# A change to a kernel

A Trainium2 kernel in Tile. Each change is traced through the code before it is run; then its result is given, and at the end why.

## The inputs

From the reference program:

~~~python
D_MODEL = 2048
BATCH = 1
SEQ = 256
DEPTH = 2
RMS_EPS = 1e-6
Q_BLOCK = 128
SSD_HEADS = 32
SSD_HEAD_DIM = 64
SSD_WIDTH = SSD_HEADS * SSD_HEAD_DIM
SSD_GROUPS = 4
SSD_STATE = 128
SSD_CONV = 4
SSD_CHUNK = 128
SSD_CONV_CH = SSD_WIDTH + 2 * SSD_GROUPS * SSD_STATE
MLA_HEADS = 16
MLA_Q_RANK = 512
MLA_KV_RANK = 512
MLA_NOPE = 128
MLA_ROPE = 64
MLA_V = 128
MLA_WIDTH = MLA_HEADS * MLA_V
ROPE_THETA = 10000.0
SB_HEADS = 16
SB_HEAD_DIM = 128
SB_WIDTH = SB_HEADS * SB_HEAD_DIM
FFN_HIDDEN = -(-(8 * D_MODEL) // (3 * 256)) * 256
IN_SPLITS = (SSD_WIDTH, SSD_CONV_CH, SSD_HEADS, MLA_Q_RANK, MLA_KV_RANK, MLA_ROPE)
IN_WIDTH = sum(IN_SPLITS)
IN_OFFSETS = tuple(int(v) for v in np.cumsum(IN_SPLITS)[:-1])
MIX_WIDTH = SSD_WIDTH + MLA_WIDTH
N_EVEN = (DEPTH + 1) // 2
N_ODD = DEPTH // 2
kernel_name = 'hybrid_ssd_mla_stickbreaking_block'
_drawn_inputs = setup_inputs
def setup_inputs(seed: int = 0) -> dict:
    key = jax.random.key(seed)
    ks = jax.random.split(key, 24)
    f32 = jnp.float32
    def dense(k, shape, fan_in):
        return jax.random.normal(k, shape, f32) * fan_in ** -0.5
    def gain(k, shape):
        return 1.0 + 0.02 * jax.random.normal(k, shape, f32)
    dt0 = jnp.exp(jax.random.uniform(ks[6], (N_EVEN, SSD_HEADS), f32, math.log(1e-3), math.log(1e-1)))
    return {
        'x': jax.random.normal(ks[0], (BATCH, SEQ, D_MODEL), f32),
        'mix_norm': gain(ks[1], (DEPTH, D_MODEL)),
        'ffn_norm': gain(ks[2], (DEPTH, D_MODEL)),
        'w_in': dense(ks[3], (N_EVEN, D_MODEL, IN_WIDTH), D_MODEL),
        'conv_w': dense(ks[4], (N_EVEN, SSD_CONV, SSD_CONV_CH), SSD_CONV),
        'conv_b': 0.02 * jax.random.normal(ks[5], (N_EVEN, SSD_CONV_CH), f32),
        'dt_bias': dt0 + jnp.log(-jnp.expm1(-dt0)),
        'a_log': jnp.log(jax.random.uniform(ks[7], (N_EVEN, SSD_HEADS), f32, 1.0, 16.0)),
        'd_skip': gain(ks[8], (N_EVEN, SSD_HEADS)),
        'ssd_norm': gain(ks[9], (N_EVEN, SSD_WIDTH)),
        'q_norm': gain(ks[10], (N_EVEN, MLA_Q_RANK)),
        'kv_norm': gain(ks[11], (N_EVEN, MLA_KV_RANK)),
        'w_uq': dense(ks[12], (N_EVEN, MLA_Q_RANK, MLA_HEADS * (MLA_NOPE + MLA_ROPE)), MLA_Q_RANK),
        'w_ukv': dense(ks[13], (N_EVEN, MLA_KV_RANK, MLA_HEADS * (MLA_NOPE + MLA_V)), MLA_KV_RANK),
        'w_out_even': dense(ks[14], (N_EVEN, MIX_WIDTH, D_MODEL), MIX_WIDTH),
        'w_qkv': dense(ks[15], (N_ODD, D_MODEL, 3 * SB_WIDTH), D_MODEL),
        'w_out_odd': dense(ks[16], (N_ODD, SB_WIDTH, D_MODEL), SB_WIDTH),
        'w_gate': dense(ks[17], (DEPTH, D_MODEL, FFN_HIDDEN), D_MODEL),
        'w_up': dense(ks[18], (DEPTH, D_MODEL, FFN_HIDDEN), D_MODEL),
        'w_down': dense(ks[19], (DEPTH, FFN_HIDDEN, D_MODEL), FFN_HIDDEN),
        'final_norm': gain(ks[20], (D_MODEL,)),
    }
def setup_inputs(seed=0):
    import zlib
    import numpy as np
    out = dict(_drawn_inputs(seed))
    spreads = {}
    factors = {'ffn_norm': 3.23,
     'conv_b': 2.815,
     'd_skip': 26.902,
     'ssd_norm': 17.462,
     'q_norm': 8.0,
     'kv_norm': 8.0,
     'final_norm': 8.228}
    for name, (base, spread) in spreads.items():
        noise = np.random.default_rng([zlib.crc32(name.encode()), seed]).standard_normal(out[name].shape)
        drawn = base * np.exp(spread * noise) if base else spread * noise
        out[name] = jnp.asarray(drawn.astype(out[name].dtype))
    for name, factor in factors.items():
        out[name] = (out[name] * factor).astype(out[name].dtype)
    return out
~~~

## The kernel

This version passes the check below. Parts that the changes do not touch are left out, as marked.

~~~python
from contextlib import ExitStack, contextmanager, nullcontext
import concourse.bass as bass
import concourse.tile as tile
from concourse import mybir
from concourse.masks import make_identity
from concourse._compat import with_exitstack
F32 = mybir.dt.float32
F32R = mybir.dt.float32r
BF16 = mybir.dt.bfloat16
AF = mybir.ActivationFunctionType
ALU = mybir.AluOpType
AX = mybir.AxisListType
P = 128
D = 2048
KD = D // P
S = 256
EPS = 1e-6
SSD_W = 2048
HID = 5632
HT = HID // P
OFF_Z, OFF_XBC, OFF_DT, OFF_CQ, OFF_CKV, OFF_KR = 0, 2048, 5120, 5152, 5664, 6176
NEG = -1.0e30
class Slot:
    def __init__(self, raw, part):
        self.raw, self.part, self.last, self.readers = raw, part, None, []
        self.left = self.time = 0
# ... lines 27 to 32 stand in the diff
        ec = ctx.enter_context
        self.cp = ec(tc.tile_pool(name="const", bufs=1))
# ... lines 35 to 41 stand in the diff
        self.banks = ["acc0", "acc1", "acc2", "acc3"]
        self.n = self.parts = 0
        self.cast = None
        self.pressing = []
        self.now, self.clock, self.tasks = 0, 0, []
        self.wprio = 100000
        tc.cur_priority = 10000000
    @contextmanager
    def priority(self, at):
        keep, self.tc.cur_priority = self.tc.cur_priority, at
        yield
        self.tc.cur_priority = keep
    @contextmanager
    def urgent(self):
        traced = self.nc.cur_bb.bb.instructions
        keep, self.tc.cur_priority = self.tc.cur_priority, self.URGENT
        last = traced[-1]
        yield
        self.tc.cur_priority = keep
# ... lines 61 to 63 left out
    def after_urgent(self):
        order = ExitStack()
        for part, ins in self.pressing:
            if part <= self.parts - len(self.slots["wh"]):
                order.enter_context(self.tc.issue_after(ins))
        self.pressing = [p for p in self.pressing if p[0] > self.parts - len(self.slots["wh"])]
        return order
    def spawn(self, gen, rank=None):
        t = {"gen": gen, "wake": self.now, "done": False, "rank": rank or self.tc.cur_priority}
        self.tasks.append(t)
        self.advance(t)
        return t
    def advance(self, t):
        try:
            with self.priority(t["rank"]):
# ... lines 79 to 87 left out
        ready = [t for t in self.tasks if t["wake"] <= self.now]
        for t in ready[:2]:
            if not t["done"]:
                self.advance(t)
    HIGH, LOW, SUMS = 4, 6, 2
# ... lines 93 to 99 stand in the diff
            at = lambda name, shape, dt, o=0: nc.alloc_sbuf_tensor_at(name, shape, dt, offset=base + 8192 * k + o)
            part = at(f"{tag}{k}", [P, 4, 512], F32R).ap()
            raw = None if tag == "wh" else at(f"{tag}{k}", [P, 4, 512], F32).ap()
            self.slots[tag].append(Slot(raw, part))
        at = lambda name, shape, q=0: nc.alloc_sbuf_tensor_at(
            name, shape, F32, offset=base + 8192 * n + 2048 * q).ap()
        self.more_high = [self.slots["wh"].pop()]
        x = lambda j, name, dt: nc.alloc_sbuf_tensor_at(
# ... lines 108 to 113 stand in the diff
            lent = lambda dt: nc.alloc_sbuf_tensor_at(
                f"lent{k}", [P, 4, 512], dt, offset=base + 8192 * (n + k)).ap()
            self.lent.append(Slot(lent(F32), lent(F32R)))
        self.spare = [at(f"spare{q}", [P, 512], q) for q in range(8)]
    def wsum(self):
        return self.wtile("wsum")
    def wtile(self, tag="w"):
        slot = min((s for s in self.slots[tag] if s.left == 0), key=lambda s: s.time)
        slot.readers, slot.left = [], -1
# ... lines 123 to 128 left out
    def overwrite(self, slot, ins, kind=mybir.DependencyClass.NoSync):
# ... lines 130 to 132 left out
    def high(self):
        slot = self.slots["wh"].pop(0)
        self.slots["wh"].append(slot)
# ... lines 136 to 139 left out
    def s2(self, shape, dt=F32):
        return self.ap.tile([P, *shape], dt, name=self.nm("s2"), tag="s2")
    def small(self, shape, tag, dt=F32, bufs=2):
        return self.sp.tile(shape, dt, name=self.nm(tag), tag=tag, bufs=bufs)
    def acc(self, shape):
        b = self.banks.pop(0)
        self.banks.append(b)
        return self.pacc.tile([P, *shape], F32, name=self.nm("acc"), tag=b, bufs=1)
    def tr(self, shape):
        return self.ptr.tile([P, *shape], F32, name=self.nm("tr"), tag="tr")
    def at(self, shape):
        return self.ptr.tile([P, *shape], F32, name=self.nm("at"), tag="tr")
# ... lines 152 to 189 left out
        self.rope = c([P, 2, 2, 32], "rope")
# ... lines 191 to 198 left out
        self.ident = c([P, P], "ident")
# ... lines 200 to 220 left out
        self.vm, self.va, self.vb = c([P, 32], "vm"), c([P, 56], "va"), c([P, 120], "vb")
        self.g_mix = (self.vm[:, 0:16], self.vm[:, 16:32])
        self.g_ffn = (self.va[:, 0:16], self.va[:, 16:32])
        self.g_ssd, self.g_q, self.g_kv = self.va[:, 32:48], self.va[:, 48:52], self.va[:, 52:56]
# ... lines 225 to 231 left out
    def vectors(self, rows, v):
        m = rows.shape[0]
        pt = self.tr([m])
        self.nc.tensor.transpose(pt, rows, self.ident[:m, :m])
        self.nc.vector.tensor_copy(v, pt)
    def rstd(self, ssq, n):
# ... lines 238 to 254 left out
    def square_sum(self, src, col):
        junk = self.s2([512])
        self.nc.scalar.activation(junk[:, :src.shape[-1]], src, AF.Square, accum_out=col)
    def split(self, hi, lo, src, weight=False):
# ... lines 259 to 265 left out
        return nc.vector.tensor_tensor(lo, src, hi.bitcast(F32), op=ALU.subtract).ins
    def transpose(self, out, src):
        if src.dtype == F32R:
            self.nc.tensor.transpose(out.bitcast(F32R), src, self.ident_r)
        else:
            self.nc.tensor.transpose(out, src, self.ident)
    def transpose_split(self, src, res, g=None, wait=3, rank=None):
        for k2 in range(2):
            yield wait if k2 == 0 else 1
            pt = self.tr([2, S])
            for k in range(2):
                for t in range(2):
                    self.transpose(pt[:, k, t * P:(t + 1) * P], src(t, 2 * k2 + k))
            if rank == 99600:
                self.rouse(1)
            hi, lo = self.s2([2, S], F32R), self.s2([2, S], F32R)
            if g is None:
                with self.urgent() if rank == self.URGENT else self.priority(rank or self.tc.cur_priority):
                    self.split(hi, lo, pt)
            else:
                with self.urgent() if rank == self.URGENT else self.priority(rank or self.tc.cur_priority):
                    gk = [g[:, kk:kk + 1] for kk in (2 * k2, 2 * k2 + 1)]
                    for k in range(2):
                        act = self.nc.scalar.activation(hi[:, k], pt[:, k], AF.Copy, scale=gk[k])
                    for k in range(2):
                        dve = self.nc.vector.scalar_tensor_tensor(lo[:, k], pt[:, k], gk[k], hi[:, k].bitcast(F32),
                                                                  op0=ALU.mult, op1=ALU.subtract)
                self.lo = dve.ins
                if rank and rank >= 99000 and k2 == 0:
                    self.first = [act.ins, dve.ins]
            res.append((hi, lo))
    def transpose_plain(self, src, res, wait=4):
        for k2 in range(2):
            yield wait if k2 == 0 else 1
# ... lines 300 to 313 stand in the diff
                else:
                    self.nc.scalar.activation(o, ps[t], func, scale=scale[:, t:t + 1])
            res.append(o)
        return res
    def load_split(self, view, nk, n):
        nc = self.nc
        for k0 in range(0, nk, 4):
# ... lines 321 to 323 left out
            with self.priority(self.wprio):
                self.wprio += 1000
                slot = self.wtile()
                w, wl = slot.raw, slot.part
                with self.priority(2 if begin else self.tc.cur_priority):
                    self.filled(slot, *[(nc.scalar if begin and n == 0 else nc.sync).dma_start(dst, src).ins
                                        for n, (dst, src) in enumerate(view(w, k0, k1))])
                self.parts += 1
                order = self.after_urgent()
                for ins in self.first if self.wprio <= 105000 else ():
                    order.enter_context(self.tc.issue_after(ins))
                wh, slot.left = self.high(), 2 * (k1 - k0)
# ... lines 336 to 339 left out
                for k in range(k0, k1):
                    res.append((wh[:, k - k0, :n], wl[:, k - k0, :n], slot))
                order.close()
            yield from res
    @staticmethod
    def cols(wd, c0, n=512, r0=0, first=False):
        def view(w, k0, k1):
            for k, step in ((0, 1), (1, 1), (2, 2)) if first and k0 == 0 else ((k0, k1 - k0),):
                yield (w[:, k - k0:k - k0 + step, :n],
                       wd[r0 + k * P:r0 + (k + step) * P, c0:c0 + n].rearrange("(k p) n -> p k n", p=P))
        return view
    def project(self, xT, view, nk, n=512, done=None, stagger=0):
        nc = self.nc
        ps = [self.acc([n]) for _ in range(2)]
        def unit(k, t, hi, lo, wh, wl, slot):
            ts = slice(t * P, (t + 1) * P)
            nc.tensor.matmul(ps[t], hi[:, ts], wh, start=k == 0, stop=False)
            self.clock += 1
            slot.used(nc.tensor.matmul(ps[t], hi[:, ts], wl, start=False, stop=False), self.clock)
            nc.tensor.matmul(ps[t], lo[:, ts], wh, start=False, stop=k == nk - 1)
        held = []
        for k, w in enumerate(self.load_split(view, nk, n)):
            ops = (*xT(k), *w)
            unit(k, 0, *ops)
            if k < nk - stagger:
                unit(k, 1, *ops)
            else:
                held.append((k, ops))
            self.tick()
        if done:
            done(0, ps[0])
        for k, ops in held:
            unit(k, 1, *ops)
        if done:
            done(1, ps[1])
        return ps
    def operand_tile(self, st, k, t):
        return tuple(o[:, t * P:(t + 1) * P] for o in self.pairs(st["xT"])(k))
    def pairs(self, blocks):
        def get(k):
            task, res = blocks[k // 4]
            self.join(task)
            hi, lo = res[k % 4 // 2]
            return hi[:, k % 2], lo[:, k % 2]
        return get
    def project_T(self, xT, view):
        nc, res = self.nc, []
        w = list(self.load_split(view, 4, 512))
        for h in range(4):
            hs = slice(h * P, (h + 1) * P)
            if h % 2 == 0:
                ps = self.acc([2, S])
# ... lines 392 to 406 left out
    def norm_block(self, st, j, g, wait=2, rank=None, blocks=False, spill=None, pause=2):
        res = []
        x = (self.xres if rank and rank < 100000 else self.xwords)[j]
        def gen():
            yield from self.transpose_split(
                lambda t, k: x[:, t, k * P:(k + 1) * P], res, g[:, 4 * j:4 * j + 4], wait, rank)
# ... lines 413 to 426 left out
    def operand_sums(self, st):
        sub = lambda o, p, q: self.nc.vector.tensor_tensor(o, p, q, op=ALU.subtract)
        add = lambda o, p, q: self.nc.vector.tensor_tensor(o, p, q, op=ALU.add)
        s1, s2, s3, s4 = ([self.s2([4, P])] * 2 for _ in range(4))
        at = lambda s, k: s[0][:, 2 * k:2 * k + 2]
        for task, _ in st["xT"][:2]:
            self.join(task)
        raw = {}
# ... lines 435 to 446 left out
        for n, a in ((5, s1), (6, s2), (7, s3), (3, s4)):
            yield 1
            hi, lo = self.s2([4, P], F32R), self.s2([4, P], F32R)
# ... lines 450 to 452 left out
    def more_sums(self, st):
# ... lines 454 to 458 left out
        for j, (hi, lo) in enumerate(st["xT"][2][1]):
# ... lines 460 to 464 left out
        s1, s2, s3, s4 = s12[:, :2], s12[:, 2:], s34[:, :2], s34[:, 2:]
# ... lines 466 to 469 left out
        for s in (s12, s34):
            yield 1
            hi, lo = self.s2([4, P], F32R), self.s2([4, P], F32R)
# ... lines 473 to 482 left out
    def norm_end(self, st, n=D):
# ... lines 484 to 491 left out
    def add_tile(self, t, c, j, scale=None):
# ... lines 493 to 501 left out
    def project_residual(self, st, view, scale=None, done=None, held=()):
        nc = self.nc
        def add(n):
            def take(t, c, s):
                if "residual" in st:
                    for task, _ in st["xT"]:
                        self.join(task)
                    self.join(st["residual"])
                nc.vector.tensor_tensor(s, c, s, op=ALU.add)
                self.add_tile(t, s, n, scale() if scale else None)
# ... lines 512 to 518 left out
    URGENT = 50000
    def operand(self):
        return {"xT": [], "A": {}, "S": [], "N": []}
    def operand_block(self, st, j, src, g, then=None, wait=1):
        nc = self.nc
        def gen():
            res = []
            for t in range(2):
                yield 2 if t == 0 else 1
                pt = self.tr([4, P])
# ... lines 529 to 537 left out
            yield wait
            self.operand_ready(st, j, res, 1)
        st["xT"].append((self.spawn(gen()), None))
    def operand_ready(self, st, j, res, pace=0):
# ... lines 542 to 552 left out
        def gen():
# ... lines 554 to 561 left out
            for n, a in enumerate((a11, a12, a22, s1, s2, a21, s4)):
                yield pace
                hi, lo = self.s2([4, P], F32R), self.s2([4, P], F32R)
                with paced():
                    self.split(hi, lo, a)
                st["S"].append((hi, lo))
        if pace:
            st["paced"] = self.spawn(gen())
# ... lines 570 to 572 left out
    def wload(self, view, k0):
        w = self.wtile()
        with self.priority(self.wprio):
            self.wprio += 100
            self.filled(w, *[self.nc.sync.dma_start(dst, src).ins for dst, src in view(w.raw, k0, k0 + 4)])
        return w
    def wsplit(self, w, uses, n=4, *kind, after=None):
        wh, wl = self.high()[:, :n], w.part[:, :n]
        self.parts += 1
        with self.priority(self.wprio), self.after_urgent(), self.tc.issue_after(after) if after else nullcontext():
            self.wprio += 100
            self.last_split = self.split(wh, wl, w.raw[:, :n], True)
        self.overwrite(w, self.last_split, *kind)
        w.left = uses
        return wh, wl, w
    def wsub(self, o, p, q, so=None, sp=None, sq=None, after=None):
        half = lambda w, n: w.raw if n is None else w.raw[:, 2 * n:2 * n + 2]
        with self.priority(self.wprio), self.tc.issue_after(after) if after else nullcontext():
            self.wprio += 100
            ins = self.nc.vector.tensor_tensor(half(o, so), half(p, sp), half(q, sq), op=ALU.subtract).ins
        for w in (p, q):
            w.readers.append(ins)
        if not o.readers:
            self.filled(o, ins)
    HALF = ("M1", "M5", "c0", "M3", "M6", "M2", "M4", "M7", "c2", "c1", "c3")
    MORE = ("M1", "M5", "c2", "t1", "t2", "t4", "n0", "n2", "n4", "M3", "M6", "M2", "t3", "M4", "n1", "M7", "n3", "c3")
    LATE = ("M1", "M5", "M3", "M6", "M2", "M7", "M4", "c0", "c1", "c2", "c3")
    def pair(self, st, va, vb, left, right, order=HALF, after=lambda m: None):
        nc = self.nc
        raw = {}
        def load(*ms):
            for m in ms:
                v = (va, vb)[int(m[2]) - 1 if m[0] == "b" else int(m[1]) % 2]
                raw[m] = self.wload(v, 4 * int(m[1]) - 4 if m[0] == "b" else 8 + int(m[1]) // 2 * 4)
        load("b11", "b12", "b22")
        b11, b12, b22 = (raw[m] for m in ("b11", "b12", "b22"))
        src = {"M1": b11, "M3": b22, "M7": b12}
        t1, t2 = self.wsum(), self.wsum()
        src["M5"], src["M6"] = t1, t2
        more = "n0" in order
# ... lines 613 to 618 left out
        if more and "more" in st:
            self.join(st["more"])
        z, p3, p2, p4 = self.banks
        self.banks = [p2, p4, z, p3]
        ps = {n: self.pacc.tile([P, 512], F32, name=self.nm("acc"), tag=b, bufs=1)
              for n, b in (("z", z), ("p3", p3), ("p2", p2), ("p4", p4))}
        todo = {"z": 7, "p3": 5, "p2": 3, "p4": 3} if more else {"z": 5, "p3": 4, "p2": 3, "p4": 3}
        started, kept = set(), {}
        def mm(b, x, y, stop=False):
            m = nc.tensor.matmul(ps[b], x, y, start=b not in started, stop=stop, skip_group_check=True)
            started.add(b)
            return m
        def add(b, x, w, keep=None):
            wh, wl, slot = w
            n = len(x)
            for k, (hi, lo) in enumerate(x):
                mm(b, hi, wh[:, k])
                mm(b, lo, wh[:, k])
                if k == 1 and n > 2:
                    self.tick()
            for k, (hi, lo) in enumerate(x):
                self.clock += 1
                slot.used(mm(b, hi, wl[:, k], stop=k == n - 1), self.clock)
            self.tick()
            todo[b] -= 1
            if keep:
                with self.urgent():
                    o = kept[keep] = self.s2([512])
                    copied = nc.scalar.copy(o, ps[b]).ins
                    if keep == "M5":
                        self.kept = copied
            with self.urgent():
                for c, q, take, t in (("p2", "M1", left, 0), ("p4", "M7", left, 1), ("z", "M5", right, 1),
                                      ("p3", "M6", right, 0)):
                    if todo[c] == 0 and q in kept:
                        todo[c] = -1
                        take(t, ps[c], kept[q])
        bank = {"M1": "z", "M6": "z", "M7": "z", "M5": "p3", "M3": "p3", "M2": "p2", "M4": "p4"}
        place = {"M1": 0, "M2": 1, "M4": 2, "M5": 3, "M6": 4, "M7": 5, "M3": 6}
        if "plain" in st:
            place.update(M5=0, M6=1, M7=2, M3=3)
        def ops(m):
            if "plain" in st and m in ("M1", "M2", "M4"):
                return [self.operand_tile(st, k + 4 * (m != "M1"), m == "M4") for k in range(4)]
            return [tuple(o[:, k] for o in st["S"][place[m]]) for k in range(4)]
        keeps = [m for m in ("M1", "M5", "M6", "M7") if not more or m in ("M6", "M7")]
        def more_ops(m):
            if m in ("M1", "M2", "M4"):
                return [self.operand_tile(st, k + 8 + 2 * (m != "M1"), m == "M4") for k in range(2)]
            n = (5, 6, 7, 3).index(int(m[1]))
            return [tuple(o[:, n % 2 * 2 + k] for o in st["N"][n // 2]) for k in range(2)]
        def halves(w, *ms):
            wh, wl, slot = w
            for n, part in enumerate(ms):
                if part is None:
                    continue
                m, keep = part
                at = slice(2 * n, 2 * n + 2)
                add(bank[m], more_ops(m), (wh[:, at], wl[:, at], slot), keep and m)
        for m in order:
            if m == "t1":
                src["n2"] = self.wsum()
                self.wsub(src["n2"], raw["c1"], raw["c0"], 0, 0, 0)
                continue
            if m == "t2":
                self.wsub(src["n2"], raw["c1"], src["n2"], 1, 1, 0)
# ... lines 685 to 716 left out
            if m == "M6":
# ... lines 718 to 720 left out
                self.wsub(src["M4"], b21, t2, after=after(m))
            if m[0] == "c":
                load(m)
                src[m] = raw[m]
            w = self.wsplit(src[m], 8 if m[0] == "c" else 4, after=self.kept if order is self.LATE and m == "M2" else None)
# ... lines 726 to 740 left out
    def lend(self):
        for slot, tag in zip(self.lent, ("wsum", "w")):
            slot.time = self.clock
            self.slots[tag].append(slot)
    def ffn(self, layer, st, gain_next):
        nc, i = self.nc, self.i
        wg, wu, wd = i["w_gate"][layer], i["w_up"][layer], i["w_down"][layer]
        rstd = None
        h = [None, None]
        def left(t, c, s):
            nonlocal rstd
            if rstd is None:
                rstd = self.norm_end(st)
            nc.vector.tensor_tensor(s, c, s, op=ALU.add)
            nc.scalar.activation(s, s, AF.Silu, scale=rstd[:, t:t + 1])
# ... lines 756 to 772 stand in the diff
                with self.urgent():
                    s = self.s2([512])
                    nc.scalar.copy(s, ps[t])
                nc.gpsimd.dma_start(self.saved[n][:, t], s, accum_op=ALU.add)
        act, held = [], []
        away = self.spawn(self.residual_away())
        for n in range(HID // 512):
# ... lines 780 to 782 left out
            act.append(gate_up(n))
# ... lines 784 to 792 left out
        self.spawn(self.residual_back())
        for n in range(4):
            if gain_next is None:
                self.final(n, self.pairs(act), self.cols(wd, n * 512, r0=8 * 512), 12)
                continue
            self.add_residual(self.project(self.pairs(act), self.cols(wd, n * 512, r0=8 * 512), 12), n)
            self.norm_block(nst, n, gain_next, blocks=True, spill=self.saved, pause=4)
        return nst
    def final(self, n, aT, view, nk):
        nc = self.nc
        if n == 0:
# ... lines 804 to 808 left out
            self.ssq = [self.small([P, 5], f"ssqf{t}", bufs=1) for t in range(2)]
            warm = self.small([P, 1], "warm")
            self.tc.keep_in_program_order(nc.scalar.activation(warm, self.ones[:, 0:1], AF.Sqrt))
        def done(t, ps):
            xs, sq = self.xres[n][:, t], self.ssq[t]
            nc.vector.tensor_tensor(xs, ps, xs, op=ALU.add)
            self.square_sum(xs, sq[:, n:n + 1])
            o = self.s2([512])
            (nc.vector if n == 3 else nc.gpsimd).tensor_tensor(o, xs, self.fg[n], op=ALU.mult)
            self.xg[t].append(o)
            if n == 2:
                nc.vector.tensor_reduce(sq[:, 4:5], sq[:, 0:3], AX.X, ALU.add)
                nc.vector.tensor_scalar(sq[:, 4:5], sq[:, 4:5], 1.0 / D, EPS, op0=ALU.mult, op1=ALU.add)
            if n < 3:
                return
            v, y, r = (self.small([P, 1], "fin" + q) for q in "vyr")
            nc.vector.tensor_scalar(v, sq[:, 3:4], 1.0 / D, sq[:, 4:5], op0=ALU.mult, op1=ALU.add)
            self.newton(v, y, r)
            for j in range(4):
                xj = self.xg[t][j]
                if j < 2:
                    nc.vector.tensor_scalar(xj, xj, r, None, op0=ALU.mult)
                else:
                    nc.scalar.activation(xj, xj, AF.Copy, scale=r)
                (nc.sync if j < 2 else nc.scalar).dma_start(self.out[0, t * P:(t + 1) * P,
                                                                     j * 512:(j + 1) * 512], xj)
        self.project(aT, view, nk, done=done, stagger=8 if n == 3 else 0)
    def stick(self, st):
        nc, i = self.nc, self.i
        wq = i["w_qkv"][0]
# ... lines 839 to 851 stand in the diff
            v = [[None, None], [None, None]]
            if g == 3:
                oT["late"] = self.spawn(self.operand_late(oT, 2))
            if g == 3:
                v = [self.evac(self.project(self.pairs(st["xT"]), cols(2, n), KD), AF.Copy, st["rstd"]) for n in (2, 3)]
            else:
                self.pair(st, cols(2, g - 1), cols(2, g), take(v[0]), take(v[1]))
            for n in (0, 1):
                res = []
                oT["xT"].append((self.spawn(self.stick_out(v[n], *weights[g - 1 + n], res, g - 1 + n, oT)), res))
        oT["residual"] = self.spawn(self.residual_late(oT))
        st = self.norm_begin()
        self.project_residual(oT, lambda n: self.cols(i["w_out_odd"][0], n * 512), None,
                              lambda n: self.norm_next(st, n, self.g_ffn[1]), ("M1", "M3"))
        return st
    def norm_next(self, st, n, g):
        if n < 2:
            self.norm_operand(st, n, g)
        else:
            self.norm_block(st, n, g, 2 if n == 2 else 6, self.URGENT)
            if n == 2:
                st["more"] = self.spawn(self.more_sums(st))
    def out_tiles(self, g):
        if g < 2:
            return [self.s2([4, P]) for _ in range(2)]
        return [(self.s2([2, S], F32R), self.s2([2, S], F32R)) for _ in range(2)]
# ... lines 878 to 883 left out
    def stick_out(self, v, ws, wts, res, g, oT):
# ... lines 885 to 887 left out
        for h in range(4):
# ... lines 889 to 891 left out
            po = self.at([S])
            nc.tensor.matmul(po, v[0][:, hs], w[:, P:3 * P], start=True, stop=False)
            nc.tensor.matmul(po[:, P:S], v[1][:, hs], w[:, 0:P], start=False, stop=True)
# ... lines 895 to 900 left out
        self.load_residual(lambda j: self.saved[j])
    def operand_late(self, st, wait):
        yield wait
        for j in range(2):
            self.join(st["xT"][j][0])
# ... lines 906 to 918 stand in the diff
        nc = self.nc
        N = 3 * P
        yield 5
        for t, _ in qk:
            self.join(t)
        zs, es, parts = [], [], []
        for h in range(4):
# ... lines 926 to 928 left out
            nc.tensor.matmul(pz[:, 0:P], kT[:, P:S], qT[:, P:S], start=True, stop=True)
            z, e = self.spare[4 * half + h][:, :N], self.s2([N])
            nc.scalar.activation(z, pz, AF.Copy, scale=P ** -0.5)
            nc.gpsimd.affine_select(z[:, 0:S], z[:, 0:S], [[0, 2], [1, P]], ALU.is_gt, NEG, base=0,
                                    channel_multiplier=-1)
            nc.scalar.activation(e, z, AF.Abs)
            last = nc.scalar.activation(e, e, AF.Exp, scale=-1.0)
            zs.append(z)
            es.append(e)
# ... lines 938 to 949 left out
        for h in range(4 + 2):
            if h < 4:
                parts.append(parted(es[h]))
            if h >= 2:
                z, (eh, el) = zs[h - 2], parts[h - 2]
                pc = self.at([N])
                for m, e in enumerate((eh, el)):
                    nc.tensor.matmul(pc, self.tri_l, e, start=m == 0, stop=False)
                for m, e in enumerate((eh, el)):
# ... lines 959 to 961 left out
                res.append(z)
            yield 2
    def even(self, st):
# ... lines 965 to 967 left out
        xdt = [[self.spare[2 * n + t] for t in range(2)] for n in range(4)]
        y = [[self.s2([512]) for _ in range(2)] for _ in range(4)]
        conv, ssd = {}, []
        for n in (4, 5, 0, 1, 2, 3):
            ps = self.project(xT, self.cols(win, OFF_XBC + n * 512, first=n == 4), KD)
# ... lines 973 to 981 stand in the diff
                cb = self.spawn(self.cb(conv[4], conv[5]))
            if n < 4:
                ssd.append(self.spawn(self.ssd_group(n, conv[n], conv[5], cb, xdt[n], y[n])))
# ... lines 985 to 991 stand in the diff
            r = self.rstd(ssq, 512)
            for t in range(2):
# ... lines 994 to 1000 stand in the diff
            ps = self.project(xT, self.cols(win, OFF_Z + n * 512), KD)
# ... lines 1002 to 1011 stand in the diff
                res = []
                uT["xT"].append((self.spawn(self.transpose_split(src, res, g, 6)), res))
        self.load_residual(lambda j: i["x"][0, :, j * 512:(j + 1) * 512].rearrange("(t p) d -> p t d", p=P))
        r_u = []
        def root():
# ... lines 1017 to 1023 stand in the diff
                nc.vector.tensor_reduce(su, ssq_u, AX.X, ALU.add)
                r_u.append(self.rstd(su, SSD_W))
        def scale():
            self.join(rooted)
            return r_u[0]
        rooted = self.spawn(root())
        wo = i["w_out_even"][0]
        self.slots["wh"] += self.more_high
        self.project_residual(uT, lambda n: self.cols(wo, n * 512), scale)
# ... lines 1033 to 1035 left out
        st = self.norm_begin()
        self.project_residual(oT, lambda n: self.cols(wo, n * 512, r0=SSD_W), None,
                              lambda n: self.norm_next(st, n, self.g_ffn[0]), ("M5", "M3"))
        return st
    def dt_and_krope(self, rstd, xT):
# ... lines 1041 to 1043 left out
        for q in range(4):
            wh, wl = self.s2([4, 96], F32R), self.s2([4, 96], F32R)
            self.split(wh, wl, self.wdt[q])
            whl.append((wh, wl))
        pd = self.at([S])
        for k in range(KD):
# ... lines 1050 to 1052 left out
            hi, lo = xT(k)
            nc.tensor.matmul(pd[:96], wh, hi, start=k == 0, stop=False)
            nc.tensor.matmul(pd[:96], wh, lo, start=False, stop=False)
            nc.tensor.matmul(pd[:96], wl, hi, start=False, stop=k == KD - 1)
        dkT = self.s2([S])[:96]
        nc.vector.tensor_copy(dkT, pd[:96])
        yield 2
        pt = self.tr([2, 96])
# ... lines 1061 to 1066 left out
        v, e, d, s2, q = (self.s2([2, 32]) for _ in range(5))
        nc.vector.tensor_tensor(v, dk[:, :, 0:32], self.hp[:, 0:1, :].to_broadcast(sh), op=ALU.add)
        nc.vector.scalar_tensor_tensor(e, v, -1.0, v, op0=ALU.mult, op1=ALU.min)
# ... lines 1070 to 1072 left out
        nc.vector.tensor_tensor(e, e, d, op=ALU.mult)
        nc.vector.tensor_tensor(s2, e, e, op=ALU.mult)
        nterm = 8
        nc.vector.tensor_scalar(q, s2, 2.0 / (2 * nterm + 1), 2.0 / (2 * nterm - 1), op0=ALU.mult, op1=ALU.add)
        for m in range(nterm - 2, -1, -1):
            nc.vector.tensor_tensor(q, q, s2, op=ALU.mult)
            nc.vector.tensor_scalar(q, q, 2.0 / (2 * m + 1), None, op0=ALU.add)
        nc.vector.tensor_tensor(q, q, e, op=ALU.mult)
        self.dt = self.small(sh, "dt", bufs=1)
        nc.vector.scalar_tensor_tensor(self.dt, v, 0.0, q, op0=ALU.max, op1=ALU.add)
        ea = self.small([P, 32], "ea", bufs=1)
        self.tc.keep_in_program_order(nc.scalar.activation(ea, self.hp[:, 1, :], AF.Exp))
        self.adt = self.small(sh, "adt", bufs=1)
        nc.vector.scalar_tensor_tensor(self.adt, self.dt, -1.0, ea.unsqueeze(1).to_broadcast(sh),
                                       op0=ALU.mult, op1=ALU.mult)
# ... lines 1088 to 1091 left out
        self.acs = self.small(sh, "acs", bufs=1)
        nc.vector.tensor_copy(self.acs, pa[:, 0])
        self.edec = self.small(sh, "edec", bufs=1)
        nc.vector.tensor_copy(self.edec[:, 1], self.acs[:, 1])
        nc.vector.tensor_tensor(self.edec[:, 0], pa[:, 1, 0], self.acs[:, 0], op=ALU.subtract)
        nc.scalar.activation(self.edec, self.edec, AF.Exp)
        yield 2
        pt = self.tr([P])
        nc.tensor.transpose(pt[:64], self.acs.rearrange("p c h -> p (c h)"), self.ident)
        acsT = self.s2([P])
# ... lines 1102 to 1108 stand in the diff
            self.apply_rope(kp[:, t, 0:1], dk[:, t:t + 1, 32:96], t, 1)
            nc.gpsimd.tensor_copy(kp[:, t, 1], kp[:, t, 0])
        yield 3
        pk = self.tr([S])
        for t in range(2):
            nc.tensor.transpose(pk[:, t * P:(t + 1) * P], kp[:, t].rearrange("p a d -> p (a d)"), self.ident)
        for a in range(2):
            half = slice(64 * a, 64 * a + 64)
            nc.vector.tensor_copy(self.kpeT[half, a], pk[half])
    def apply_rope(self, dst, src, t, h):
        nc = self.nc
# ... lines 1120 to 1135 stand in the diff
            pt = self.tr([2, S])
# ... lines 1137 to 1143 stand in the diff
                ch, ok = 4 * n + 2 * k2 + k, o[:, k]
                tap = lambda j: self.vb[:, 24 * j + ch:24 * j + ch + 1]
                nc.scalar.activation(ok, pt[:, k], AF.Identity, scale=tap(3), bias=self.conv_b[:, ch:ch + 1])
                for j in (2, 1, 0):
                    s = 3 - j
                    nc.vector.scalar_tensor_tensor(ok[:, s:], pt[:, k, :S - s], tap(j), ok[:, s:],
                                                   op0=ALU.mult, op1=ALU.add)
            nc.scalar.activation(o, o, AF.Silu)
    def cb(self, b, c):
# ... lines 1153 to 1158 left out
        for c in range(2):
# ... lines 1160 to 1165 left out
            nc.gpsimd.affine_select(m, m, [[0, 4], [1, P]], ALU.is_ge, 0.0, base=0, channel_multiplier=-1)
            self.cbT.append(m)
            yield 1
        pt = self.tr([4, P])
        for g in range(4):
            nc.tensor.transpose(pt[:, g], bT[g // 2][:, g % 2, 0:P], self.ident)
        self.b0 = self.s2([4, P])
        nc.vector.tensor_copy(self.b0, pt)
    def ssd_group(self, g, conv, cconv, cb, xdt, y):
# ... lines 1175 to 1201 left out
        for t in range(2):
            pt = self.tr([512])
            for k in range(4):
                nc.tensor.transpose(pt[:, k * P:(k + 1) * P], xT[k // 2][:, k % 2, t * P:(t + 1) * P], self.ident)
            nc.vector.tensor_tensor(v3(xdt[t]), v3(pt), bc(self.dt[:, t, hs]), op=ALU.mult)
            nc.vector.tensor_tensor(v3(y[t]), v3(pt), bc(self.hp[:, 2, hs]), op=ALU.mult)
            yield 1
        xd = self.s2([512])
        nc.gpsimd.tensor_tensor(v3(xd), v3(xdt[0]), bc(self.edec[:, 0, hs]), op=ALU.mult)
# ... lines 1211 to 1213 left out
        st = self.s2([512])
# ... lines 1215 to 1224 left out
        nc.tensor.matmul(po, cT[g // 2][:, g % 2, P:S], st, start=True, stop=True)
        yo = self.s2([512])
        nc.vector.tensor_tensor(v3(yo), v3(po), bc(self.edec[:, 1, hs]), op=ALU.mult)
        nc.gpsimd.tensor_tensor(y[1], y[1], yo, op=ALU.add)
    def mla_group(self, g, cq, ckv, oT):
        nc, i = self.nc, self.i
        wuq = i["w_uq"][0].rearrange("(k p) (h c) -> p k h c", p=P, c=192)
        wkv = i["w_ukv"][0].rearrange("(k p) (h c) -> p k h c", p=P, c=256)
        h0 = 4 * g
        def heads(wd, c0, n):
            def view(w, k0, k1):
                for k in range(k0, k1):
# ... lines 1237 to 1243 stand in the diff
        o, left = self.out_tiles(g), [0, 1, 2, 3]
        def done(h):
            left.remove(h)
            if g < 2 and not left:
                with self.priority(10000000):
                    self.operand_ready(oT, g, o, 1)
        tasks = [self.spawn(self.mla_head(h, qp, q, k, v, g, o, 2 + 4 * h, done), self.URGENT) for h in range(4)]
        oT["xT"].append((self.spawn(self.wait_all(tasks)), o))
    def wait_all(self, tasks):
# ... lines 1253 to 1261 stand in the diff
            self.apply_rope(rp[:, t], qp[:, t], t, 4)
        def gen():
            yield 7
# ... lines 1265 to 1272 stand in the diff
        return self.spawn(gen(), self.URGENT), res
    def mla_head(self, h, qp, q, k, v, g, o, wait, done):
        nc = self.nc
        scale = 192 ** -0.5
        yield wait
        for t, _ in (qp, q, k):
            self.join(t)
        qpT, qT, kT = qp[1][0][:, h // 2], q[1][h // 2][:, h % 2], k[1][h // 2][:, h % 2]
        sc = self.at([3 * P])
        for q0, q1, c0, ks in ((0, P, 0, P), (P, S, P, S)):
            dst = sc[:, c0:c0 + ks]
            nc.tensor.matmul(dst, qT[:, q0:q1], kT[:, 0:ks], start=True, stop=False)
            nc.tensor.matmul(dst, qpT[:, q0:q1], self.kpeT[:, h % 2, 0:ks], start=False, stop=False)
            nc.tensor.matmul(dst[:, ks - P:ks], self.identb, self.cmask, start=False, stop=True)
        mx, sm = self.small([P, 2], "mx"), self.small([P, 2], "sm")
# ... lines 1288 to 1291 left out
        nc.vector.tensor_scalar(mx, mx, -scale, None, op0=ALU.mult)
        for t in range(2):
            nc.scalar.activation(p[:, regs[t]], sc[:, regs[t]], AF.Exp, scale=scale, bias=mx[:, t:t + 1],
                                 accum_out=sm[:, t:t + 1])
        nc.vector.reciprocal(sm, sm)
        for t in range(2):
            nc.vector.tensor_scalar(p[:, regs[t]], p[:, regs[t]], sm[:, t:t + 1], None, op0=ALU.mult)
        yield 7
        pt = self.tr([3 * P])
        for b in range(3):
            nc.tensor.transpose(pt[:, b * P:(b + 1) * P], p[:, b * P:(b + 1) * P], self.ident)
        pT = self.s2([3 * P])
        nc.scalar.copy(pT, pt)
# ... lines 1305 to 1314 left out
        st = self.norm_begin()
# ... lines 1316 to 1318 left out
        st = self.even(st)
        st = self.ffn(0, st, self.g_mix[1])
        st = self.stick(st)
# ... lines 1322 to 1350 left out
~~~

## The check

Each version is built for the chip and then run in the instruction-level simulator with its race detector on. The run must end, and the outputs must be finite and agree with the reference within bounds. A version can fail by a data race, a semaphore race, a deadlock, NaN or inf, wrong values, a read of memory that it has not written, or a refusal by the build. The simulator fills memory that was never written with NaN and refuses most reads of bytes that still belong to an earlier tile. Tile gives a tile its slot at its first write; tiles of one tag take their slots in the order in which the code first writes them, while other ready work may be reordered; a deadlock over slots is found when the kernel is built. The race detector takes semaphore waits and drains, with what follows from them, as order. Queue order serves between TensorE's matmuls and transposes, except in the row-tile case below; on another engine it does not order a compute instruction's write after an earlier compute instruction's read, whatever the distance. It also counts as data races, when nothing orders them, two engines on one PSUM bank and 32-partition quadrant, reads included; two matmuls from different row tiles of one tiling mode into one bank and quadrant; and two Pool instructions in which different Q7 cores both read or both write the same 16 partitions, the cores being counted from each operand's start partition. A wait on an engine's compute instruction covers its earlier compute instructions. Most reads of SBUF or PSUM bytes last written under another tensor's name are refused, padding included.

## Change 1, to the kernel above

~~~diff
--- before.py
+++ after.py
@@ -27,6 +27,9 @@
     def used(self, product, time):
         self.last, self.time = product.ins, time
         self.left -= 1
+class Twin:
+    def __init__(self, raw, words):
+        self.raw, self.words = raw, words
 class Trunk:
     def __init__(self, ctx, tc, ins, out):
         self.tc, self.nc, self.i, self.out = tc, tc.nc, ins, out
@@ -35,7 +38,7 @@
         self.sp = ec(tc.tile_pool(name="small", bufs=2))
         self.dp = ec(tc.tile_pool(name="scratch", bufs=1, space=bass.MemoryType.DRAM))
         self.weight_slots()
-        self.ap = ec(tc.tile_pool(name="acts", bufs=42))
+        self.ap = ec(tc.tile_pool(name="acts", bufs=40))
         ps = bass.MemoryType.PSUM
         self.pacc = ec(tc.tile_pool(name="pacc", bufs=1, space=ps))
         self.ptr = ec(tc.tile_pool(name="ptr", bufs=4, space=ps))
@@ -93,7 +96,7 @@
     def weight_slots(self):
         nc, n = self.nc, self.HIGH + self.LOW + self.SUMS
         base = -(-nc.sbuf_base // 256) * 256
-        nc.alloc_sbuf_tensor("arena", [P, n * 2048 + 4096], F32, align_bytes=256)
+        nc.alloc_sbuf_tensor("arena", [P, n * 2048 + 4096 + 2048], F32, align_bytes=256)
         self.slots = {"wh": [], "w": [], "wsum": []}
         for k in range(n):
             tag = "wh" if k < self.HIGH else "w" if k < self.HIGH + self.LOW else "wsum"
@@ -108,6 +111,13 @@
             f"{name}{j}", [P, 2, 512], dt, offset=base + 8192 * n + 4096 * j).ap()
         self.xres = [x(j, "xres", F32) for j in range(4)]
         self.xwords = [x(j, "xwords", F32R) for j in range(4)]
+        more = lambda name, shape, t, o=0, dt=F32: nc.alloc_sbuf_tensor_at(
+            name, shape, dt, offset=base + 8192 * n + 16384 + 2048 * t + o).ap()
+        self.kpeT = more("kpeT", [P, 2, S], 2)
+        self.rope4 = {c: [more(f"rope{c}4{q}", [P, 4, 32], 3, 1024 * m + 512 * q) for q in range(2)]
+                      for m, c in enumerate("ab")}
+        self.twins = [Twin(more(f"twin{t}", [P, 512], t), more(f"twinwords{t}", [P, 512], t, 0, F32R))
+                      for t in range(4)]
         self.saved = [self.dp.tile([P, 2, 512], F32, name=f"saved{j}") for j in range(4)]
         self.lent = []
         for k in range(2):
@@ -300,14 +310,14 @@
             pt = self.tr([2, S])
             for k in range(2):
                 for t in range(2):
-                    self.nc.tensor.transpose(pt[:, k, t * P:(t + 1) * P], src(t, 2 * k2 + k), self.ident)
+                    self.transpose(pt[:, k, t * P:(t + 1) * P], src(t, 2 * k2 + k))
             o = self.s2([2, S])
             self.nc.vector.tensor_copy(o, pt)
             res.append(o)
-    def evac(self, ps, func=AF.Copy, scale=None):
+    def evac(self, ps, func=AF.Copy, scale=None, twins=None):
         res = []
         for t in range(2):
-            o = self.s2([512])
+            o = twins[t].raw if twins else self.s2([512])
             with self.urgent():
                 if scale is None:
                     self.nc.scalar.copy(o, ps[t])
@@ -756,17 +766,14 @@
             h[t] = s
         def right(t, c, s):
             nc.vector.tensor_tensor(s, c, s, op=ALU.add)
-            nc.vector.scalar_tensor_tensor(h[t], s, rstd[:, t:t + 1], h[t], op0=ALU.mult, op1=ALU.mult)
-            words = self.s2([512], F32R)
-            nc.gpsimd.dma_start(words.bitcast(F32), h[t])
-            h[t] = words
+            nc.vector.scalar_tensor_tensor(self.twins[t].raw, s, rstd[:, t:t + 1], h[t], op0=ALU.mult, op1=ALU.mult)
         def gate_up(n):
             self.pair(st, self.cols(wg, n * 512), self.cols(wu, n * 512), left, right,
                       self.MORE if n >= 3 else self.HALF,
                       lambda m: st["lo"] if n == 0 and m in ("M3", "M6") else None)
             res = []
             return self.spawn(self.transpose_split(
-                lambda t, k, h=tuple(h): h[t][:, k * P:(k + 1) * P], res, wait=10 if n < HID // 512 - 1 else 6, rank=self.URGENT)), res
+                lambda t, k: self.twins[t].words[:, k * P:(k + 1) * P], res, wait=10 if n < HID // 512 - 1 else 6, rank=self.URGENT)), res
         def down(act, n0, n):
             ps = self.project(self.pairs(act), self.cols(wd, n * 512, r0=n0 * 512), 4 * len(act))
             for t in range(2):
@@ -839,13 +846,12 @@
         oT, take, weights = self.operand(), self.scaled(st), []
         cols = lambda part, g: self.cols(wq, part * 2048 + g * 512)
         for g in range(4):
-            raw = [[None, None], [None, None]]
-            self.pair(st, cols(0, g), cols(1, g), take(raw[0]), take(raw[1]))
+            self.pair(st, cols(0, g), cols(1, g), take(twins=self.twins[:2]), take(twins=self.twins[2:]))
             qk, wts = [], []
-            for r in raw:
+            for r in (self.twins[:2], self.twins[2:]):
                 res = []
                 qk.append((self.spawn(self.transpose_plain(
-                    lambda t, k, r=r: r[t][:, k * P:(k + 1) * P], res)), res))
+                    lambda t, k, r=r: r[t].words[:, k * P:(k + 1) * P], res)), res))
             weights.append((self.spawn(self.stick_weights(qk, wts, g & 1)), wts))
             if g in (0, 2):
                 continue
@@ -906,13 +912,15 @@
         self.operand_ready(st, 1, st["A"][1], 1)
     def scaled(self, st, func=AF.Copy):
         nc = self.nc
-        def to(res):
+        def to(res=None, twins=None):
             def take(t, c, s):
                 if "rstd" not in st:
                     st["rstd"] = self.norm_end(st)
                 nc.vector.tensor_tensor(s, c, s, op=ALU.add)
-                nc.scalar.activation(s, s, func, scale=st["rstd"][:, t:t + 1])
-                res[t] = s
+                o = twins[t].raw if twins else s
+                nc.scalar.activation(o, s, func, scale=st["rstd"][:, t:t + 1])
+                if res:
+                    res[t] = s
             return take
         return to
     def stick_weights(self, qk, res, half):
@@ -973,9 +981,9 @@
             if n == 4:
                 self.late_vectors()
                 rstd = self.norm_end(st)
-            raw = self.evac(ps, AF.Copy, rstd)
+            raw = self.evac(ps, AF.Copy, rstd, self.twins)
             res = []
-            conv[n] = (self.spawn(self.conv(raw, n, res)), res)
+            conv[n] = (self.spawn(self.conv(n, res)), res)
             if n == 4:
                 self.dt_task = self.spawn(self.dt_and_krope(rstd, xT))
             if n == 5:
@@ -985,7 +993,7 @@
         cT = []
         for off, g in ((OFF_CQ, self.g_q), (OFF_CKV, self.g_kv)):
             ps = self.project(xT, self.cols(win, off), KD)
-            raw = self.evac(ps, AF.Copy, rstd)
+            raw = self.evac(ps, AF.Copy, rstd, self.twins)
             ssq = self.small([P, 2], "ssqc")
             for t in range(2):
                 self.square_sum(raw[t], ssq[:, t:t + 1])
@@ -994,7 +1002,7 @@
                 nc.vector.tensor_scalar(raw[t], raw[t], r[:, t:t + 1], None, op0=ALU.mult)
             res = []
             cT.append((self.spawn(self.transpose_split(
-                lambda t, k, raw=raw: raw[t][:, k * P:(k + 1) * P], res, g, 6)), res))
+                lambda t, k: self.twins[t].words[:, k * P:(k + 1) * P], res, g, 6)), res))
         ssq_u = self.small([P, 2, 4], "ssq")
         uT = self.operand()
         for n in range(4):
@@ -1002,10 +1010,10 @@
             sz = self.evac(ps, AF.Silu, rstd)
             self.join(ssd[n])
             for t in range(2):
-                nc.gpsimd.tensor_tensor(y[n][t], y[n][t], sz[t], op=ALU.mult)
+                nc.gpsimd.tensor_tensor(self.twins[t].raw, y[n][t], sz[t], op=ALU.mult)
                 if n < 3:
-                    self.square_sum(y[n][t], ssq_u[:, t, n:n + 1])
-            src, g = lambda t, k, n=n: y[n][t][:, k * P:(k + 1) * P], self.g_ssd[:, 4 * n:4 * n + 4]
+                    self.square_sum(self.twins[t].raw, ssq_u[:, t, n:n + 1])
+            src, g = lambda t, k: self.twins[t].words[:, k * P:(k + 1) * P], self.g_ssd[:, 4 * n:4 * n + 4]
             if n < 2:
                 self.operand_block(uT, n, src, g)
             else:
@@ -1017,7 +1025,7 @@
             yield 7
             for t in range(2):
                 with self.tc.issue_after(self.kept):
-                    self.square_sum(y[3][t], ssq_u[:, t, 3:4])
+                    self.square_sum(self.twins[t].raw, ssq_u[:, t, 3:4])
             yield 4
             su = self.small([P, 2], "ssqs")
             with self.priority(self.URGENT):
@@ -1102,7 +1110,6 @@
         nc.vector.tensor_copy(acsT[:64], pt[:64])
         self.acs_rows = self.dp.tile([64, P], F32, name="acs_rows")
         nc.gpsimd.dma_start(self.acs_rows, acsT[:64])
-        self.kpeT = self.small([P, 2, S], "kpeT", bufs=1)
         nc.vector.memset(self.kpeT, 0.0)
         kp = self.s2([2, 2, 64])
         for t in range(2):
@@ -1120,16 +1127,22 @@
         cos = self.rope[:, t, 0:1, :].to_broadcast([P, h, 32])
         sin = self.rope[:, t, 1:2, :].to_broadcast([P, h, 32])
         a, b = src[:, :, 0:32], src[:, :, 32:64]
-        t1, t2 = (self.small([P, h, 32], f"rope{c}{h}") for c in "ab")
+        def pair():
+            if h != 4:
+                return tuple(self.small([P, h, 32], f"rope{c}{h}") for c in "ab")
+            for c in "ab":
+                self.rope4[c].append(self.rope4[c].pop(0))
+            return tuple(self.rope4[c][1] for c in "ab")
+        t1, t2 = pair()
         tt = nc.gpsimd.tensor_tensor
         tt(t1, a, cos, op=ALU.mult)
         tt(t2, b, sin, op=ALU.mult)
         tt(dst[:, :, 0:32], t1, t2, op=ALU.subtract)
-        t1, t2 = (self.small([P, h, 32], f"rope{c}{h}") for c in "ab")
+        t1, t2 = pair()
         tt(t1, a, sin, op=ALU.mult)
         tt(t2, b, cos, op=ALU.mult)
         tt(dst[:, :, 32:64], t1, t2, op=ALU.add)
-    def conv(self, raw, n, res):
+    def conv(self, n, res):
         nc = self.nc
         for k2 in range(2):
             yield (8 if n == 4 else 2) if k2 == 0 else 1
@@ -1137,7 +1150,7 @@
             for k in range(2):
                 for t in range(2):
                     c = (2 * k2 + k) * P
-                    nc.tensor.transpose(pt[:, k, t * P:(t + 1) * P], raw[t][:, c:c + P], self.ident)
+                    self.transpose(pt[:, k, t * P:(t + 1) * P], self.twins[t].words[:, c:c + P])
             o = self.s2([2, S])
             res.append(o)
             for k in range(2):
@@ -1237,7 +1250,7 @@
                     yield (w[:, k - k0, :4 * n].rearrange("p (h c) -> p h c", c=n),
                            wd[:, k, h0:h0 + 4, c0:c0 + n])
             return view
-        qp = self.evac_rope(self.project(cq, heads(wuq, 128, 64), 4, 256))
+        qp = self.evac_rope(self.project(cq, heads(wuq, 128, 64), 4, 256), self.twins[g % 2])
         q = self.project_T(cq, heads(wuq, 0, 128))
         k = self.project_T(ckv, heads(wkv, 0, 128))
         v = self.evac(self.project(ckv, heads(wkv, 128, 128), 4))
@@ -1253,9 +1266,9 @@
         yield 1 << 30
         for t in tasks:
             self.join(t)
-    def evac_rope(self, ps):
-        nc = self.nc
-        rp, res = self.s2([2, 4, 64]), []
+    def evac_rope(self, ps, twin):
+        nc = self.nc
+        rp, res = twin.raw.rearrange("p (t h d) -> p t h d", t=2, h=4), []
         qp = self.s2([2, 4, 64])
         for t in range(2):
             nc.scalar.copy(qp[:, t], ps[t])
@@ -1265,8 +1278,7 @@
             pt = self.tr([2, S])
             for h in range(2):
                 for t in range(2):
-                    nc.tensor.transpose(pt[:, h, t * P:(t + 1) * P],
-                                        rp[:, t, 2 * h:2 * h + 2].rearrange("p a d -> p (a d)"), self.ident)
+                    self.transpose(pt[:, h, t * P:(t + 1) * P], twin.words[:, (2 * t + h) * P:(2 * t + h + 1) * P])
             o = self.s2([2, S])
             nc.vector.tensor_copy(o, pt)
             res.append(o)
~~~

### Trace

1. The hunks, in order.
   - `Twin` is a new pair of handles, `raw` and `words`.
   - The `acts` pool goes from 42 to 40 slots.
   - The arena grows by 2048 fp32 per partition (8192 B).
   - `weight_slots` adds `kpeT`, `rope4` and four twins behind the 16384 B of `xres`.
   - `transpose_plain`, `conv` and the rope transposes go through `self.transpose`.
   - `evac` takes `twins`.
   - `ffn.right` writes `twins[t].raw`, and the DMA into `words` is removed.
   - `stick` and `scaled` put q and k into four twins.
   - `even` puts the conv inputs, cq/ckv and the gated y into twins 0 and 1.
   - `kpeT` and the h=4 rope temporaries leave the small pool.
   - `evac_rope` uses `twins[g % 2]`.

2. Space. `"acts"` slots hold up to 2048 B (`[P, 512]` fp32, `[2, S]`, `[4, P]`), so two fewer give back 4096 B. The arena takes 8192 B. `kpeT` returned 2048 B. `ropea4` and `ropeb4`, each `[P, 4, 32]` with two buffers, returned 4 × 512 = 2048 B. The sum is 8192 − 4096 − 2048 − 2048 = 0. No growth.

3. Layout of the new region, in bytes from `base + 8192 * n + 16384`. Twin t covers 2048t to 2048t+2048, so twin 3 ends at 8192. `base + 8192 * n + 16384` is the end of the old arena (`n * 2048 + 4096` words), and the new end is 8192 further. `kpeT` covers 4096 to 6144, exactly twin 2. The rope buffers start at 6144, 6656, 7168 and 7680, exactly filling twin 3. Do these overlaps meet in time? `self.twins[2:]` appears only in `stick`. `kpeT` and `rope4` are used only under `even`, which is followed by `ffn(0)`. `evac`, given all of `self.twins`, indexes only t = 0 and 1. There is no live overlap.

4. Rope rotation. Each `pair()` call moves the front buffer to the back and returns element 1, the one just moved. Call 1 gives q=0, call 2 gives q=1, call 3 gives q=0. Writes and reads inside one call use the same names. The buffers alternate properly.

5. Shapes. `twin.raw.rearrange("p (t h d) -> p t h d", t=2, h=4)` gives 2·4·64 = 512. The old slice `rp[:, t, 2 * h:2 * h + 2]` starts at 256t + 128h, and the new one at `(2 * t + h) * P`, which is the same. For t=1, h=1 it covers 384 to 512. Correct.

6. Is a buffer rewritten before its transposes are issued?
   - `even`: n=4 waits 8, then 1. The next `evac` comes after 16 ticks of `project`.
   - cq and ckv wait 6 and 1 against 16 ticks.
   - y[2] waits 6 against the 16 ticks of the Z projection for n=3. The last y is read during `project_residual`, and its delayed `square_sum` is reached at the latest through `self.join(rooted)` in `scale()`.
   - mla: group g uses twin `g % 2` and waits 7. Group g+1 uses the other twin.
   - `ffn`: `wait=10`. In the next pair `right` runs only near the end, after most of its adds, each with at least one tick.
   - `stick`: `wait=4`, with the next takes again far into the pair. `ready[:2]` could delay a task, but only two transpose tasks and a few others are live.
   In the order of the code, each read precedes the next write. A reader that runs late would get the next group's data, but no printed count shows one.

7. Are the scheduling edges there? The twins are raw allocations at fixed addresses, and no manual edge is added from the writer of `raw` to the reader of `words`. The passing code overlays `spare` on `xres` and writes `z` and `xdt` there without any printed manual edge. That suggests dependencies found by address. `filled` and `overwrite` add edges for the weight slots, but their bodies are left out. An ordering fault is therefore not established. If tracking goes by name, it would be a race.

8. Engines and dtypes. The transposes read an F32R source with `self.ident_r` and write `out.bitcast(F32R)`. The Trainium skill (PSUM page) says that transposes write the input dtype uncast, and this one is 4 bytes wide. ACT, DVE and Pool write `raw` in SBUF, which is legal. The transpose lines of `operand_block` (529 to 537) are left out, so whether they take F32R words cannot be seen.

9. Who writes the bytes of `words`, and under which name? The handles come from two calls: `more(f"twin{t}", [P, 512], t)` and `more(f"twinwords{t}", [P, 512], t, 0, F32R)`. These are two tensors with one address. In the first use, `evac` takes `o = twins[t].raw if twins else self.s2([512])`, and ACT writes all 512 columns of `twin0` and `twin1`. After 8 ticks `conv` issues `self.transpose(pt[:, k, t * P:(t + 1) * P], self.twins[t].words[:, c:c + P])`, a TensorE read under `twinwords0` and `twinwords1`. A search of the new lines for a write to any `.words` finds none: `evac`, `right`, `take`, the Pool multiply and `evac_rope` all write `.raw`.

10. Does the check allow such a read? It states that most reads of bytes last written under another tensor's name are refused. The weight slots obey this: DMA writes `w.raw`, the split reads `w.raw` and writes `w.part`, and the matmuls read `w.part`. `spare` is written and read as `spare`. The removed `ffn` code obeyed it too: `nc.gpsimd.dma_start(words.bitcast(F32), h[t])` wrote the words under their own name, since a bitcast keeps the tensor.

11. Does `xwords` contradict this? `norm_block` reads `self.xwords[j]` when it has no rank below 100000, while `final` writes `xres`. No printed line fills `xwords`. The URGENT calls read `xres` instead, and the unranked `ffn` call has a `spill` and `pause=4`. This fits a DMA refill of the words under their own name, though a plain alias is not excluded. It neither proves nor removes the finding.

12. The other twin reads repeat the pattern: `twins[t].words` in `transpose_split` and as `src` of `operand_block`, `r[t].words` in `transpose_plain`, and `twin.words` in `evac_rope`. The raw reads (`square_sum(self.twins[t].raw, ...)`, the in-place `tensor_scalar` on `raw[t]`) keep the name and are sound.

13. Weighing. Space, layout, indices and reuse distance close. What remains is step 9. Every new `words` read meets bytes last written as `twin{t}`, and the first is in `conv` for n=4 in layer 0, on every schedule. By the stated rule it is refused. A race comes second, if tracking is by name. A pass is possible if the unseen `xwords` path is the same kind of alias and is accepted. The forecast is a refused read of memory holding another tensor's data.

Verdict before the run: it reads memory that it has not written, or goes out of bounds (chance of passing: 40 in 100).

### Result

The version deadlocked.

~~~text
DeadlockException: Deadlock detected!
Tile s2_642_6057 (needed by I-6058, InstTensorCopy from kernel.py::657) is waiting for a slot of tag 's2' of pool 'acts' (bufs=40); all of that tag's slots are held by s2_543_4812, s2_544_4813, s2_545_4822, s2_546_4823, s2_547_4834, s2_548_4835, s2_549_4844, s2_550_4845, s2_551_4856, s2_552_4857, s2_554_4869, s2_555_4870, s2_556_4881, s2_557_4882, s2_563_4986, s2_564_4987, s2_567_5006, s2_568_5007, s2_573_5047, s2_574_5048, s2_576_5062, s2_577_5063, s2_595_5353, s2_596_5354, s2_600_5376, s2_601_5377, s2_602_5388, s2_603_5389, s2_605_5400, s2_606_5401, s2_615_5619, s2_616_5620, s2_618_5636, s2_ [cut]
If the tiles on a line above must be live at the same time, raise bufs= for their tag or give some of them another tag.
  line 1359, in kernel: with tile.TileContext(nc) as tc:
~~~

## Trying a fix

The message says that `s2_642_6057`, written at kernel.py::657, finds all 40 `acts` slots held; the list is cut. Counted through the diff, line 657 is `copied = nc.scalar.copy(o, ps[b]).ins` in `pair`. From the numbering, likely the fourth gate/up pair, `MORE` order: `S` holds 14 tiles, two `xT` blocks 8, `N` 4, and three finished activations 12, so 38. The kept M1 and M5 make 40; M6 waits and M7 would be the 42nd. M1 lives on as `h[0]` until M6 has been used, so nothing frees a slot. `bufs=40` set this off: the DMA copy that the change dropped was not live at this peak. Two tiles need another home. Raising `bufs` would lose the balanced space; twins 2 and 3 lie idle throughout `ffn`. The copies in `down` need the same relief beside waiting activations.

~~~diff
--- before.py
+++ after.py
@@ -608,5 +608,5 @@
     MORE = ("M1", "M5", "c2", "t1", "t2", "t4", "n0", "n2", "n4", "M3", "M6", "M2", "t3", "M4", "n1", "M7", "n3", "c3")
     LATE = ("M1", "M5", "M3", "M6", "M2", "M7", "M4", "c0", "c1", "c2", "c3")
-    def pair(self, st, va, vb, left, right, order=HALF, after=lambda m: None):
+    def pair(self, st, va, vb, left, right, order=HALF, after=lambda m: None, room=()):
         nc = self.nc
         raw = {}
@@ -654,5 +654,5 @@
             if keep:
                 with self.urgent():
-                    o = kept[keep] = self.s2([512])
+                    o = kept[keep] = room[keep] if keep in room else self.s2([512])
                     copied = nc.scalar.copy(o, ps[b]).ins
                     if keep == "M5":
@@ -771,5 +771,6 @@
             self.pair(st, self.cols(wg, n * 512), self.cols(wu, n * 512), left, right,
                       self.MORE if n >= 3 else self.HALF,
-                      lambda m: st["lo"] if n == 0 and m in ("M3", "M6") else None)
+                      lambda m: st["lo"] if n == 0 and m in ("M3", "M6") else None,
+                      {"M5": self.twins[2].raw, "M6": self.twins[3].raw})
             res = []
             return self.spawn(self.transpose_split(
@@ -779,5 +780,5 @@
             for t in range(2):
                 with self.urgent():
-                    s = self.s2([512])
+                    s = self.twins[2 + t].raw
                     nc.scalar.copy(s, ps[t])
                 nc.gpsimd.dma_start(self.saved[n][:, t], s, accum_op=ALU.add)
~~~

M5 and M6 leave the pool in every gate/up pair, so the counted peak is 38 + 2 = 40 with M1 and M7. The space total is unchanged. Both values are dead after `right`, before `down` or the next pair writes twins 2 and 3 under the same name. Risks: `stick` also lost two slots and gets no relief, its left-out lines prevent a full count, and the build stopped before the `words` reads of step 9 could be tested. Chance of passing: 57 in 100.

The patched version passed the check.

The run confirms that relief in `ffn` ends the deadlock; the patched version was not run on a chip. The patch cures the fault. It adds an order: a `down` copy waits for the earlier DMA from its twin. That "copies in `down` need the same relief" guesses at left-out lines. "gets no relief" holds for the patch only: since change 1, `take` writes q and k to twins, so their `acts` tiles end sooner.

## Why change 1 failed

What decides is that a tile waits until a slot of its tag is free, and that instructions which can free one only after the waiting copy never do. The rule comes from the message and from the check's account of slots. Before the change, the pool of 42 slots covered the fullest moment of the gate/up pairs. The `words` tiles that the change removed were likely gone by then, since their transposes begin after `wait=10`.

On a chip. The build stops while the instructions are being ordered, so no program exists and nothing reaches a chip.

The trace in hindsight. Step 2 stopped short: "two fewer give back 4096 B ... No growth." Its byte sum is right, but it treats the smaller `bufs` as space only and never asks whether live `s2` tiles fall by two at the fullest moment. The printed counts would have shown the danger: seven pairs appended to `st["S"]`, two from `more_sums`, two pairs per `transpose_split`, and four `keep` tiles, none of which the change moved to a twin.

Step 9 names the writers and readers rightly. What is false is the conclusion drawn from it in steps 10, 12 and 13, and with it the forecast and the verdict. They took the rule on another tensor's name to refuse `words` over `raw`; the patched version keeps every such read and is not refused. Step 11 left that open rather than settling it. The race that step 7 raised and step 13 ranked second would stand in the patched version too, and none is reported there. The layout and shapes of steps 3 to 5 recount correctly.

To carry over. When a change lowers `bufs` because some tiles moved to fixed buffers, count the tiles of that tag that are still live at the fullest point and check that they fit the new `bufs`. A moved tile lowers that count only if it was live there. Equal bytes do not show it.
